# A change to a kernel

A Trainium2 kernel in raw Bass. Each change is traced through the code before it is run; then its result is given, and at the end why.

## The inputs

From the reference program:

~~~python
D_MODEL = 1024
BATCH = 1
SEQ = 128
DEPTH = 1
DEC_BATCH = 1
DEC_SEQ = 512
PAST_LEN = 128
GRID_W = 64
N_FOUR_GROUPS = 4
FOUR_GROUP = 128
FOUR_W = N_FOUR_GROUPS * FOUR_GROUP
N_HEADS = 4
HEAD_K = 128
HEAD_V = 128
HGRN_K_W = N_HEADS * HEAD_K
HGRN_V_W = N_HEADS * HEAD_V
D_FF = 2816
CHUNK = 32
N_MOD = 9
EPS = 1e-6
IN_COLS = FOUR_W + 3 * HGRN_K_W + 2 * HGRN_V_W + 2 * D_MODEL
kernel_name = "hybrid_fnet_hgrn2_macaron_diffusion_step"
_drawn_inputs = setup_inputs
def setup_inputs(seed: int = 0) -> dict:
    key = jax.random.key(seed)
    ks = jax.random.split(key, 17)
    n = jax.random.normal
    f32 = jnp.float32
    return {
        "x_prompt": n(ks[0], (BATCH, SEQ, D_MODEL), f32),
        "x_sample": n(ks[1], (DEC_BATCH, DEC_SEQ, D_MODEL), f32),
        "state_hgrn": 0.5 * n(ks[2], (DEC_BATCH, DEPTH, 2, N_HEADS, HEAD_K, HEAD_V), f32),
        "c": n(ks[3], (DEC_BATCH, D_MODEL), f32),
        "c_ctx": n(ks[4], (D_MODEL,), f32),
        "w_mod": 0.5 * D_MODEL ** -0.5 * n(ks[5], (DEPTH, D_MODEL, N_MOD * D_MODEL), f32),
        "b_mod": 0.01 * n(ks[6], (DEPTH, N_MOD * D_MODEL), f32),
        "norm_pre": 1.0 + 0.05 * n(ks[7], (DEPTH, 3, D_MODEL), f32),
        "norm_post": 1.0 + 0.05 * n(ks[8], (DEPTH, 3, D_MODEL), f32),
        "ffn_w_in": D_MODEL ** -0.5 * n(ks[9], (DEPTH, 2, D_MODEL, 2 * D_FF), f32),
        "ffn_w_out": D_FF ** -0.5 * n(ks[10], (DEPTH, 2, D_FF, D_MODEL), f32),
        "w_in": D_MODEL ** -0.5 * n(ks[11], (DEPTH, D_MODEL, IN_COLS), f32),
        "w_four": FOUR_W ** -0.5 * n(ks[12], (DEPTH, FOUR_W, D_MODEL), f32),
        "hgrn_gain": 1.0 + 0.05 * n(ks[13], (DEPTH, HGRN_V_W), f32),
        "w_hgrn": HGRN_V_W ** -0.5 * n(ks[14], (DEPTH, HGRN_V_W, D_MODEL), f32),
        "w_out": D_MODEL ** -0.5 * n(ks[15], (DEPTH, D_MODEL, D_MODEL), f32),
        "lb_logits": 0.5 * n(ks[16], (DEPTH + 1, 2, HGRN_K_W), f32),
    }
def setup_inputs(seed=0):
    import zlib
    import numpy as np
    out = dict(_drawn_inputs(seed))
    spreads = {}
    factors = {'state_hgrn': 8.0, 'norm_post': 3.451, 'hgrn_gain': 6.248}
    for name, (base, spread) in spreads.items():
        noise = np.random.default_rng([zlib.crc32(name.encode()), seed]).standard_normal(out[name].shape)
        drawn = base * np.exp(spread * noise) if base else spread * noise
        out[name] = __import__('jax').numpy.asarray(drawn.astype(out[name].dtype))
    for name, factor in factors.items():
        out[name] = (out[name] * factor).astype(out[name].dtype)
    return out
~~~

## The kernel

This version passes the check below. Parts that the changes do not touch are left out, as marked.

~~~python
import concourse.bass as bass
from concourse import mybir
P = 128
D = 1024
KT = D // P
CTX, LAT = 128, 512
T = CTX + LAT
HALF = T // 2
QT = T // 4
NCH = T // P
DFF = 2816
FT = DFF // P
# ... lines 13 to 20 left out
u8 = mybir.dt.uint8
ACT = mybir.ActivationFunctionType
# ... lines 23 to 45 stand in the diff
MOD_AFTER = [2, 3, 5]
EARLY_GATES = 3
# ... lines 48 to 59 left out
def plan():
    base, buf, free, order, need, fresh = {}, [], [], [], [], []
    held, landed = {}, {}
    for name, count, ring, again in STAGES:
        base[name] = len(buf)
# ... lines 65 to 83 left out
    base["end"] = len(buf)
    half = FT // 2
    for f in ("0", "1"):
        free[base[f"out{f}A"] + 3] = base[f"out{f}A"] - 1
        free[base[f"out{f}B"] + 1] = base[f"out{f}A"] + half + 5
        free[base[f"out{f}B"] + 2] = base[f"out{f}A"] + half + 9
    for n, k in ((0, 11), (2, 14), (4, 17), (6, 21), (7, 21)):
        free[base["vuA"] + n] = base["out0B"] + half + k // 2
# ... lines 92 to 102 stand in the diff
                       t_const, t_dft, t_mask, y_prompt, y_sample, new_state):
    BASE, BUF, FREE, ORDER, NEED, FRESH = plan()
# ... lines 105 to 108 left out
    def place(name, shape, dtype, at=None):
# ... lines 110 to 112 left out
        if at is None:
# ... lines 114 to 125 left out
    M32 = place("M32", [P, FT, T], fp32, at=mid_at)
    slab_at = [top[0] + 8192 * s for s in range(3)]
    top[0] += 3 * 8192
    TT = [place(f"TT{s}", [P, T], fp32) for s in (0, 1)]
# ... lines 130 to 148 left out
    def slab_buffer(name, at, row=P):
        step = KT * P * 4 if row == P else P * 4
        hi = place(f"{name}_hi", [P, KT, row], fp32r, at=at)
# ... lines 152 to 172 left out
    W = []
    for name, count, _, _ in STAGES:
# ... lines 175 to 220 left out
    T2, T1, T4 = combination("T2", FT), combination("T1", FT + 4), combination("T4", FT + 8)
    T3 = (Hhi[:, 0:KH, HALF:T], Hlo[:, 0:KH, HALF:T])
    T3_IN = [place(f"T3_in{f}", [P, KH, HALF], fp32, at=tile_at(n)) for f, n in enumerate((6, 14))]
    BSUM = [place(f"BSUM{f}", [P, KH, HALF], fp32, at=tile_at(n)) for f, n in enumerate((4, 20))]
    A_P1, A_U2 = TT[0][:, 0:HALF], TT[0][:, HALF:T]
    A_U3, A_C22 = TT[1][:, 0:HALF], TT[1][:, HALF:T]
    A_C12, A_C21 = TT[2][:, 0:HALF], TT[2][:, HALF:T]
# ... lines 228 to 246 left out
    def sem(name):
        if name not in sems:
            sems[name] = nc.alloc_semaphore(name)
        return sems[name]
    raw_full = [sem(f"raw_full{s}") for s in range(13)]
    hi_done, lo_done = sem("hi_done"), sem("lo_done")
    slab_done = sem("slab_done")
# ... lines 254 to 267 left out
    def y_need(b, t, blk):
        grp = int(t > 2)
        if t in (2, 4):
            return slab_done, BASE[out_stage(b, grp)] + (blk + 1) * out_slabs(b)
# ... lines 272 to 278 left out
    def level_ap(tensor, hd, first, tokens, h):
        base = tensor[:, 0, hd % 2, first:first + tokens]
        return bass.AP(base.tensor, base.offset,
# ... lines 282 to 291 stand in the diff
    S_AT = ring_entries()
    def seven_banks(f, p):
        if (f, p) == (0, 0):
            return [bank(n)[:, 0:HALF] for n in (4, 5, 0, 3)]
        sets = (((4, 2, 0, 3), (5, 2, 1, 3)), ((4, 5, 0, 1), (6, 7, 2, 3)))[f]
        return [bank(n)[:, 0:HALF] for n in sets[p % 2]]
# ... lines 298 to 307 left out
    def _(sp):
# ... lines 309 to 315 left out
        def load(i, k0, kn, src):
            if FREE[i] >= 0:
                sp.wait_ge(slab_done, FREE[i] + 1)
            sp.dma_start(W[i][2][:, k0:k0 + kn, :], src).then_inc(raw_full[BUF[i]], 16)
        def load_wide(i, w, k, first_col):
            if FREE[i] >= 0:
                sp.wait_ge(slab_done, FREE[i] + 1)
# ... lines 323 to 331 left out
        def load_pair(first, w, j):
            load(first, 0, KT, w[:, :, j * P:(j + 1) * P])
            load(first + 1, 0, KT, w[:, :, DFF + j * P:DFF + (j + 1) * P])
        def load_gains(b):
            sp.wait_ge(sem("g_out"), 16)
            sp.wait_ge(slab_done, BASE[OUT_A[b]] + (0 if b == 1 else 1))
# ... lines 338 to 365 left out
            load_mod(i)
# ... lines 367 to 378 stand in the diff
        wo0 = ffn_w_out[0, 0].rearrange("(k p) n -> p k n", p=P)
# ... lines 380 to 388 left out
        for hd in range(NH):
            for m, first_col in enumerate((W_IN_Q, W_IN_ZF, W_IN_ZB, W_IN_G)):
# ... lines 391 to 394 left out
        for m, (kind, n) in enumerate(MERGE):
# ... lines 396 to 402 left out
                load(i, 0, KT, wi[:, :, at:at + P])
# ... lines 404 to 413 stand in the diff
        for t in range(NCH - 1):
# ... lines 415 to 423 left out
    def _(pool):
        def subtract(i, k0, k1):
            hi, lo, full = W[i]
            return nc.gpsimd.tensor_tensor(lo[:, k0:k1, :], full[:, k0:k1, :], hi[:, k0:k1, :].bitcast(fp32),
                                           ALU.subtract)
        for i, half in FIRST_LO:
            pool.wait_ge(hi_done, i + 1)
            if half == 0 and i:
                pool.wait_ge(sem("h0_ready"), (1, KT // 2)[i - 1])
            subtract(i, 4 * half, 4 * half + 4).then_inc(sem("first_lo"), 1)
# ... lines 434 to 450 stand in the diff
            low(*(x[:, :, :] for x in s1)).then_inc(sem("seven_lo"), 1)
            pool.wait_ge(sem("seven_hi"), 7 * p + 5)
            low(*(x[:, 0:KH, :] for x in value)).then_inc(sem("seven_lo"), 1)
            pool.wait_ge(sem("seven_hi"), 7 * p + 6)
            low(*(x[:, KH:KT, :] for x in value)).then_inc(sem("seven_lo"), 1)
            pool.wait_ge(sem("seven_hi"), 7 * p + 7)
            low(*(x[:, :, :] for x in s4)).then_inc(sem("seven_lo"), 1)
        for n, i in enumerate(FRESH):
            if n < 3 or i in LO_DVE:
                continue
# ... lines 461 to 467 stand in the diff
                pool.wait_ge(sem("y_sum"), NCH)
            pool.wait_ge(hi_done, n + 1)
            for k in range(0, KT, step):
                m = subtract(i, k, k + step)
            m.then_inc(lo_done, 1)
    @block.tensor
    def _(pe):
        mm = nc.tensor.matmul
        def passes(i, hi, lo):
            return enumerate(((W[i][0], hi), (W[i][0], lo), (W[i][1], hi)))
        def slab_ready(i):
            n = ORDER[i]
            if FRESH[n] in LO_DVE:
                pe.wait_ge(sem("lo_dve"), LO_DVE.index(FRESH[n]) + 1)
            else:
                pe.wait_ge(lo_done, n + 1 - 3 - sum(1 for i in LO_DVE if i < FRESH[n]))
        def slab(i, outs, x, spans, k_of=range(KT), lead=True, tail=True):
            for n, k in enumerate(k_of):
                hi, lo = x[n]
# ... lines 487 to 495 left out
        def wide(i, hi, lo, k, tiles, bank_of, lead, tail, done=None, used_up=True):
# ... lines 497 to 507 left out
            if used_up:
                m.then_inc(slab_done, 1)
# ... lines 510 to 527 left out
        def mod_slab(w, i, first=False):
# ... lines 529 to 601 left out
        def mixer_out():
# ... lines 603 to 619 left out
            for t in GROUP[1]:
                for m in range(2 * n):
# ... lines 622 to 624 left out
                    if (t, m) in ((3, 3), (3, 7), (4, 5)):
# ... lines 626 to 632 stand in the diff
                    pe.wait_ge(sem("u3_done"), n)
                elif grp == 0:
                    pe.wait_ge(sem("hid_b"), n)
                    pe.wait_ge(sem("c21_done"), n)
                elif blk == 0:
                    pe.wait_ge(sem("hid_b"), n)
# ... lines 639 to 651 left out
        def product(out, w, x, add=False):
            for k in range(KH):
                for a, (wk, xk) in enumerate(((w[0], x[0]), (w[0], x[1]), (w[1], x[0]))):
                    m = mm(out, wk[:, k, :], xk[:, k, :], start=not add and k == 0 and a == 0,
                           stop=k == KH - 1 and a == 2, skip_group_check=add)
            return m
        def quadrant(x, k0, k1, c0=None, c1=None):
            if c0 is None:
# ... lines 660 to 662 left out
        b11, b21, b22 = quadrant(H, 0, KH, 0, HALF), quadrant(H, KH, KT, 0, HALF), quadrant(H, KH, KT, HALF, T)
        def seven_products(f, p):
            _, gate, value = seven_slabs(f, p)
# ... lines 666 to 695 stand in the diff
            pe.wait_ge(sem("seven_lo"), 5 * p + 3)
            pe.wait_ge(sem("u2_done"), p + 1)
            if first:
                pe.wait_ge(sem("t3_lo"), f + 1)
            product(y, quadrant(value, 0, KH), T3, True).then_inc(sem("product"), 1)
            pe.wait_ge(sem("seven_lo_dve"), 2 * p + 2)
            pe.wait_ge(sem("p1_copied"), p + 1)
            product(x, quadrant(gate, KH, KT), b21, True).then_inc(slab_done, 1)
            pe.wait_ge(sem("seven_lo"), 5 * p + 4)
            if first:
                pe.wait_ge(sem("t_lo"), 3 * f + 3)
            elif not (f and second):
                pe.wait_ge(sem("c21_done"), back)
            product(v, quadrant(value, KH, KT), T4).then_inc(slab_done, 1)
            pe.wait_ge(sem("seven_lo"), 5 * p + 5)
            pe.wait_ge(sem("c22_done"), p + 1)
            product(z, s4, b22, True).then_inc(sem("product"), 1)
        def first_slab(n, ks):
            pe.wait_ge(sem("first_lo"), FIRST_LO.index((n, ks[-1] // 4)) + 1)
            for k in ks:
                pe.wait_ge(sem("h0_ready"), k + 1)
                hi, lo = h_tiles[k]
# ... lines 718 to 721 left out
            if ks[-1] == KT - 1:
                m.then_inc(slab_done, 1)
# ... lines 724 to 731 left out
        def late_mods(n):
            if n in MOD_AFTER:
                late_mod(MOD_AFTER.index(n))
# ... lines 735 to 741 left out
        first_slab(2, (1, 2, 3))
# ... lines 743 to 749 stand in the diff
                slab(3, both(1), h_tiles, SPAN2).then_inc(slab_done, 1)
                late_mods(3)
            else:
                slab_ready(2 * j)
                pe.wait_ge(sem("gate_ready"), j)
                slab(2 * j, both(0), h_tiles, SPAN2).then_inc(slab_done, 1)
                late_mods(2 * j)
                slab_ready(2 * j + 1)
                pe.wait_ge(sem("hid_ready"), j)
# ... lines 759 to 765 stand in the diff
            if p == last_mod + 1:
# ... lines 767 to 773 left out
        for grp, stage in enumerate(("vuA", "vuB")):
            for m in range(8):
                blk, k = m // 4, 2 * (m % 4)
                if m == 0:
                    pe.wait_ge(sem("h_lo"), 3 if grp == 0 else NCH)
# ... lines 779 to 789 left out
        def quarter(i, pr, part):
# ... lines 791 to 794 left out
            if part == 3:
                m.then_inc(slab_done, 1)
# ... lines 797 to 808 left out
        def level(hd, lev):
            pe.wait_ge(sem("kx_ready"), 7 * hd + lev)
            pe.wait_ge(sem("q_done"), 8 * hd + lev)
            if lev == 1:
                if hd:
                    pe.wait_ge(sem("o_full"), hd)
                else:
                    pe.wait_ge(sem("h_lo"), NCH)
# ... lines 817 to 937 left out
        def branch(m, n):
# ... lines 939 to 950 left out
            slab(i, both(b), [(Ohi[k], Olo[k]) for k in range(NH)], SPAN2, range(NH, KT)).then_inc(slab_done, 1)
        for m, (kind, n) in enumerate(MERGE):
# ... lines 953 to 957 left out
            for part in range(4):
# ... lines 959 to 969 left out
                if m == 4 and part == 2:
# ... lines 971 to 977 stand in the diff
            for u in range(2):
                i = BASE["in1A"] + 2 * j + u
                slab_ready(i)
                if j == 1:
# ... lines 982 to 1000 stand in the diff
        last_slabs()
    @block.scalar
    def _(act):
        A = nc.scalar.activation
        prepared = [0]
        def next_hi():
# ... lines 1007 to 1009 left out
            A(W[i][0], W[i][2], ACT.Copy).then_inc(hi_done, 1)
        def after_slab(i, lag=1):
            act.wait_ge(slab_done, i + 1)
# ... lines 1013 to 1043 left out
        def mod_rows(slabs, rows):
            act.wait_ge(sem("mod_mm"), slabs)
            A(rows[:, :], PP[3][:, 0, :], ACT.Copy).then_inc(sem("modrow"), 1)
        def first_hi(k):
            act.wait_ge(sem("h0_32"), k + 1)
            A(Hhi[:, k, :], HL32[:, k, :], ACT.Copy).then_inc(sem("h0_hi"), 1)
# ... lines 1050 to 1081 left out
        def h_hi(b, t):
            act.wait_ge(sem("h_32"), b * NCH + t + 1)
            act.wait_ge(sem("h_32b"), b * NCH + t + 1)
            A(Hhi[:, :, tile_cols(t)], HL32[:, :, tile_cols(t)], ACT.Copy).then_inc(sem("h_hi"), 1)
# ... lines 1086 to 1092 left out
        def out_group(b, grp):
# ... lines 1094 to 1097 left out
            for m in range(2 * n if (b, grp) != (2, 1) else 2 * n - LAST):
                after_slab(i + m, 2 if grp else 1)
                if m == n - 1:
# ... lines 1101 to 1107 stand in the diff
                if grp == 1 and b == 2 and m in (0, 1, 2):
                    y_std(b, m)
            for t in GROUP[grp]:
                y_square(b, t, 1)
# ... lines 1112 to 1124 stand in the diff
                t, step = m // 6, m % 6
# ... lines 1126 to 1131 left out
                elif t < 3 and step == 5:
                    h_high_half(b, t)
                    h_hi(b, t)
        def mixer_boundary():
            i = BASE["woA"]
# ... lines 1137 to 1181 left out
        def gate_out(n, outs):
            if n:
                act.wait_ge(sem("hid_ready"), n)
            A(outs[0], outs[1], ACT.Silu).then_inc(sem("gate_ready"), 1)
        def late_rows(p):
# ... lines 1187 to 1189 left out
            if p == last_mod + 4:
                act.wait_ge(sem("g_T"), 1)
                A(GROW[:, :], PP[3][0:48, 1, 3 * P:4 * P], ACT.Copy).then_inc(sem("g_rows"), 1)
                act.wait_ge(sem("g_rows"), 1)
                act.dma_start(g_rows, GROW[:, :]).then_inc(sem("g_out"), 16)
        def gate_highs(f, p):
            i, gate, _ = seven_slabs(f, p)
            act.wait_ge(raw_full[BUF[i]], NEED[i])
            for k in (0, KH):
                A(gate[0][:, k:k + KH, :], gate[2][:, k:k + KH, :], ACT.Copy).then_inc(sem("seven_hi"), 1)
# ... lines 1200 to 1206 stand in the diff
            act.wait_ge(sem("s_made"), 4 * p + 3)
            A(value[0][:, 0:KH, :], value[2][:, 0:KH, :], ACT.Copy).then_inc(sem("seven_hi"), 1)
            act.wait_ge(raw_full[BUF[i + 1]], NEED[i + 1])
# ... lines 1210 to 1257 stand in the diff
            after_slab(2 * j + 1)
# ... lines 1259 to 1262 left out
        for grp, stage in enumerate(("vuA", "vuB")):
            for m in range(8):
# ... lines 1265 to 1267 left out
                if m % 4 == 3:
                    blk = m // 4
                    at = (0, 3)[blk] if grp == 0 else (0, 2)[blk] - 3
                    for t in GROUP[grp]:
                        A((VT, UT)[blk][:, t, :], bank(at + t), ACT.Copy).then_inc(sem("vu_out"), 1)
        heads = BASE["heads"]
        def evac_slab(h, m):
            i = heads + 4 * h + m
            act.wait_ge(slab_done, i + 1)
# ... lines 1277 to 1284 left out
        def level_keys(hd, lev):
# ... lines 1286 to 1293 left out
            A(KX[lev % 2][:, :].rearrange("p (b e c) -> p b e c", e=2, c=h), level_ap(KD, hd, 0, T, h),
              ACT.Copy).then_inc(sem("kx_ready"), 1)
# ... lines 1296 to 1312 left out
        def context_states(hd):
# ... lines 1314 to 1317 left out
            A(SO[:, :, :], PP[pr][:, :, 0:P], ACT.Copy).then_inc(sem("so_ready"), 1)
# ... lines 1319 to 1330 left out
        def positions_re(g):
# ... lines 1332 to 1334 left out
            A(VRI[:, 0, :], PP[1][:, 0, 0:NF], ACT.Copy).then_inc(sem("v_re"), 1)
        def channels_im(g):
            act.wait_ge(sem("yf_ready"), g + 1)
            A(VRI[:, 0, :], PP[1][:, 1, 0:NF], ACT.Copy).then_inc(sem("im_moved"), 1)
        load_states(0)
        for h in range(NH):
# ... lines 1341 to 1358 left out
            A(ATN[:, :, :], near(pair_of(h, 0)), ACT.Copy).then_inc(sem("at_start"), 1)
# ... lines 1360 to 1362 left out
        def gate_sigmoid(m, n, pr):
            act.wait_ge(slab_done, merge + m + 1)
# ... lines 1365 to 1373 left out
        def y_high(g):
            act.wait_ge(sem("y_four"), g + 1)
            A(Yhi[g][:, :], YF[:, g, :], ACT.Copy).then_inc(sem("y_hi"), 1)
        def o_high(hd):
            act.wait_ge(sem("o_full"), hd + 1)
            A(Ohi[hd][:, :], GT[:, hd, :], ACT.Copy).then_inc(sem("o_hi"), 1)
        def merged_hi(n):
            act.wait_ge(sem("mg_ready"), n + 1)
            A(MGhi[:, n, :], TT[2][:, :], ACT.Copy).then_inc(sem("mg_hi"), 1)
# ... lines 1383 to 1400 left out
        for m, (kind, n) in enumerate(MERGE):
# ... lines 1402 to 1407 left out
                gate_sigmoid(m, n, int(kind == "gb"))
# ... lines 1409 to 1426 stand in the diff
    @block.vector
    def _(dve):
        V = nc.vector
        chain = [0]
        def link(ins):
            chain[0] += 1
            ins.then_inc(sem("dve_chain"), 1)
            dve.wait_ge(sem("dve_chain"), chain[0])
        V.memset(S2[:, :, :], 0.0).then_inc(sem("s2_zero"), 1)
        V.memset(ones_d[:, :], 1.0 / D).then_inc(sem("ones_set"), 1)
        link(V.memset(SEL[:, :, :], 0.0))
# ... lines 1438 to 1446 left out
        V.tensor_tensor(LB[:, 2, :], VB[:, 12:20], LB[:, 0, :], ALU.subtract).then_inc(sem("lb_max"), 1)
# ... lines 1448 to 1482 left out
        for r in range(2):
# ... lines 1484 to 1488 left out
            for k in ks:
# ... lines 1490 to 1492 left out
                V.tensor_tensor(Hlo[:, k, :], HL32[:, k, :], Hhi[:, k, :].bitcast(fp32), ALU.subtract)\
                    .then_inc(sem("h0_ready"), 1)
# ... lines 1495 to 1499 left out
        def y_gain(b, t, blk):
            dve.wait_ge(sem("g_in"), 32 * (b + 1))
            dve.wait_ge(sem("y_ss"), y_seq(b, t, blk) + 1)
            V.tensor_tensor(YB[:, 4 * blk:4 * blk + 4, tile_cols(t)], quads(bank(y_bank(b, t, blk))),
                            gains_of(t)[:, 4 * blk:4 * blk + 4, :], ALU.mult).then_inc(sem("y_g"), 1)
# ... lines 1505 to 1508 left out
        def x_add(b, t):
# ... lines 1510 to 1512 left out
            V.scalar_tensor_tensor(quads(XTOK[:, t, :]), YB[:, :, tile_cols(t)], ST[:, 4, t:t + 1],
                                   quads(XTOK[:, t, :]), ALU.mult, ALU.add).then_inc(sem("x_new"), 1)
        def x_add_last():
# ... lines 1516 to 1518 left out
            for half in range(2):
                ks, cols = slice(4 * half, 4 * half + 4), slice(half * WIDE, half * WIDE + WIDE)
                V.scalar_tensor_tensor(quads(XTOK[:, 4, cols]), YB[:, ks, tile_cols(4)], ST[:, 4, 4:5],
                                       quads(XTOK[:, 4, cols]), ALU.mult, ALU.add).then_inc(sem("x_last"), 1)
# ... lines 1523 to 1533 left out
        def h_low(b, t):
            dve.wait_ge(sem("h_hi"), b * NCH + t + 1)
            V.tensor_tensor(Hlo[:, :, tile_cols(t)], HL32[:, :, tile_cols(t)], Hhi[:, :, tile_cols(t)].bitcast(fp32),
                            ALU.subtract).then_inc(sem("h_lo"), 1)
        def slab_low(stage, m):
            i = BASE[stage] + m
            assert i in LO_DVE
            hi, lo, full = W[i]
            dve.wait_ge(hi_done, ORDER[i] + 1)
            V.tensor_tensor(lo, full, hi.bitcast(fp32), ALU.subtract).then_inc(sem("lo_dve"), 1)
# ... lines 1544 to 1595 left out
        def whole(k0, c0, out):
# ... lines 1597 to 1607 stand in the diff
            V.tensor_tensor(T1[2][:, :, :], t3[:, :, :], bsum[:, :, :], ALU.subtract).then_inc(sem("t_made"), 1)
            dve.wait_ge(sem("t_made"), 4 * f + 1)
            link(whole(KH, HALF, bsum))
            V.tensor_tensor(T2[2][:, :, :], bsum[:, :, :], T1[2][:, :, :], ALU.subtract).then_inc(sem("t_made"), 1)
            V.tensor_tensor(t3[:, :, :], bsum[:, :, :], t3[:, :, :], ALU.subtract).then_inc(sem("t_made"), 1)
# ... lines 1613 to 1623 stand in the diff
            V.tensor_tensor(s1[2][:, :, :], a21, a22, ALU.add).then_inc(sem("s_made"), 1)
            if third:
                dve.wait_ge(sem("product"), 5 * (p - 2) + 5)
            dve.wait_ge(sem("s_made"), 4 * p + 1)
            V.tensor_tensor(s2[2][:, :, :], s1[2][:, :, :], a11, ALU.subtract).then_inc(sem("s_made"), 1)
            V.tensor_tensor(a21, a11, a21, ALU.subtract).then_inc(sem("s_made"), 1)
# ... lines 1630 to 1636 stand in the diff
            V.tensor_tensor(s4[2][:, :, :], gate[2][:, KH:KT, :], s2[2][:, :, :], ALU.subtract)\
                .then_inc(sem("s_made"), 1)
# ... lines 1639 to 1645 stand in the diff
                .then_inc(sem("seven_lo_dve"), 1)
# ... lines 1647 to 1663 stand in the diff
                .then_inc(sem("mid_split"), 1)
# ... lines 1665 to 1670 left out
            V.memset(LB[:, 0, 0:1], 0.0).then_inc(sem("mod_set"), 2)
# ... lines 1672 to 1681 stand in the diff
                dve.wait_ge(sem("product"), 5 * n + 2)
                if n:
                    dve.wait_ge(sem("c12_done"), n)
# ... lines 1685 to 1691 stand in the diff
                    whole_low(f, 0)
                dve.wait_ge(sem("product"), 5 * n + 4)
# ... lines 1694 to 1696 left out
                dve.wait_ge(sem("u3_done"), n + 1)
# ... lines 1698 to 1724 stand in the diff
            if j == 0:
                token_combinations(0)
            if j == 1:
                first_sums(0, 0)
                last_sum(0, 0)
                lows(0, 0)
# ... lines 1731 to 1743 left out
        def mix_tiles():
# ... lines 1745 to 1750 left out
            V.tensor_tensor(UT[:, 2, :], UM[:, 0, :], UM[:, 1, :], ALU.subtract).then_inc(sem("u_mixed"), 1)
# ... lines 1752 to 1757 left out
        def gated(h, m, dst):
# ... lines 1759 to 1761 left out
            V.tensor_tensor(two(dst), two(TT[0][:, :]), halves(0), ALU.mult).then_inc(sem("tt0_free"), 1)
# ... lines 1763 to 1777 left out
        def scale_queries(hd, lev):
# ... lines 1779 to 1793 left out
            V.tensor_tensor(tot[:, :, :, 0], tot[:, :, :, 0], tot[:, :, :, h], ALU.mult).then_inc(sem("f_done"), 1)
# ... lines 1795 to 1914 left out
        for m, (kind, n) in enumerate(MERGE):
# ... lines 1916 to 1918 left out
            dve.wait_ge(slab_done, BASE["merge"] + m + 1)
# ... lines 1920 to 1949 left out
                h_low(1, t - 1)
# ... lines 1951 to 1972 stand in the diff
_INS = ["x_prompt", "x_sample", "state_hgrn", "c", "c_ctx", "w_mod", "b_mod", "norm_pre", "norm_post", "ffn_w_in",
# ... lines 1974 to 2006 left out
~~~

## The check

Each version is built for the chip and then run in the instruction-level simulator with its race detector on. The run must end, and the outputs must be finite and agree with the reference within bounds. A version can fail by a data race, a semaphore race, a deadlock, NaN or inf, wrong values, a read of memory that it has not written, or a refusal by the build. The simulator fills memory that was never written with NaN and refuses most reads of bytes that still belong to an earlier tile. The race detector takes semaphore waits and drains, with what follows from them, as order. Queue order serves between TensorE's matmuls and transposes, except in the row-tile case below; on another engine it does not order a compute instruction's write after an earlier compute instruction's read, whatever the distance. It also counts as data races, when nothing orders them, two engines on one PSUM bank and 32-partition quadrant, reads included; two matmuls from different row tiles of one tiling mode into one bank and quadrant; and two Pool instructions in which different Q7 cores both read or both write the same 16 partitions, the cores being counted from each operand's start partition. A wait on an engine's compute instruction covers its earlier compute instructions. Most reads of SBUF or PSUM bytes last written under another tensor's name are refused, padding included.

## Change 1, to the kernel above

~~~diff
--- before.py
+++ after.py
@@ -23,23 +23,26 @@
 ALU = mybir.AluOpType
 GROUP = ((0, 1, 2), (3, 4))
 G_COLS = ((0, 384), (384, 640))
-EARLY_PAIRS = 3
-SEVEN = FT - EARLY_PAIRS
+EARLY = (3, 2)
+SEVEN = tuple(FT - e for e in EARLY)
+SEVEN_AT = (0, SEVEN[0])
+SEVEN_END = (SEVEN[0], SEVEN[0] + SEVEN[1])
+HIDDEN = (EARLY[0], EARLY[0] + EARLY[1], EARLY[0] + 2 * EARLY[1])
 KH = KT // 2
 SEVENTHS = ("in0s", "in1s")
 KEEP = [6, 7, 8, 9, 10]
 STAGES = [
-    ("in0", 2 * EARLY_PAIRS, [0, 1, 2, 11, 0, 1], False),
-    ("in0s", 2 * SEVEN, [12, 2, 0, 1], False),
+    ("in0", 2 * EARLY[0], [0, 1, 2, 11, 0, 1], False),
+    ("in0s", 2 * SEVEN[0], [12, 2, 0, 1], False),
     ("out0A", FT, [0, 1, 2, 3], False), ("out0B", FT, [2, 4, 5, 0, 1], False),
     ("vuA", 8, [6, 0, 7, 1, 8, 2, 9, 10], False), ("vuB", 8, [6, 0, 7, 1, 8, 2, 9, 10], True),
     ("heads", 4 * NH, [0, 1, 2], False),
     ("merge", 3 * KT, [1, 2, 0], False),
     ("woA", KT, KEEP[:3] + [1, 2, 0] + KEEP[3:], False),
     ("woB", KT, KEEP[:3] + [1, 2, 0] + KEEP[3:], True),
-    ("in1A", 2 * EARLY_PAIRS, KEEP[:2] + [1, 2, 0] + KEEP[2:3], False),
-    ("in1B", 2 * EARLY_PAIRS, KEEP[:2] + [1, 2, 0] + KEEP[2:3], True),
-    ("in1s", 2 * SEVEN, [12, 9] + [1, 2, 0, 12] * SEVEN, False),
+    ("in1A", 2 * EARLY[1], KEEP[:2] + [1, 2], False),
+    ("in1B", 2 * EARLY[1], KEEP[:2] + [1, 2], True),
+    ("in1s", 2 * SEVEN[1], [12, 9, 0, 8] + [1, 2, 12, 0] * SEVEN[1], False),
     ("out1A", FT, [1, 2, 0, 3], False), ("out1B", FT, [0, 4, 5, 1, 2], False),
 ]
 MOD_ROUNDS = ((0, 2), (1, 3))
@@ -92,11 +95,12 @@
     branch = base["merge"] + MERGE.index(("br", 3))
     for n, after in ((0, branch), (1, branch), (2, branch), (6, base["woA"] - 1), (7, base["woA"] - 1)):
         free[base["woA"] + n] = after
-    for n, after in ((0, base["woA"]), (1, base["woA"] + 1)) + ((5, base["in1A"] - 1),):
+    for n, after in ((0, base["woA"]), (1, base["woA"] + 1)):
         free[base["in1A"] + n] = after
     free[base["in0s"]] = 3
     free[base["in1s"]] = base["in1A"] - 1
     free[base["in1s"] + 1] = base["in1A"] - 1
+    free[base["in1s"] + 3] = base["in1A"] - 1
     return base, buf, free, order, need, fresh
 def hybrid_step_kernel(nc, x_prompt, x_sample, state_hgrn, c, c_ctx, w_mod, b_mod, norm_pre, norm_post,
                        ffn_w_in, ffn_w_out, w_in, w_four, hgrn_gain, w_hgrn, w_out, lb_logits,
@@ -282,10 +286,12 @@
                        [[4 * T, P], [2 * h, tokens // (2 * h)], [2 * T + h, 2], [1, h]])
     def early_bank(grp, j, u):
         return ((4, 0), (6, 2))[grp][j % 2] + u
+    def first_tokens(f):
+        return (T1, T2) if f else (T2, T1)
     def ring_entries():
         s1, s2, s4, spare_one = 0, 1, 2, 3
         entries = []
-        for _ in range(SEVEN):
+        for _ in range(max(SEVEN)):
             entries.append((RING[s1], RING[s2], RING[s4]))
             s1, s2, s4, spare_one = s2, spare_one, s1, s4
         return entries
@@ -367,12 +373,12 @@
         for n in (4, 5):
             load_in0(n)
         next_mod(2)
-        j = EARLY_PAIRS
+        j = EARLY[0]
         load(BASE["in0s"] + 1, 0, KT, w0[:, :, DFF + j * P:DFF + (j + 1) * P])
         sp.wait_ge(sem("mod_mm"), MOD_EARLY + 2)
         load(BASE["in0s"], 0, KT, w0[:, :, j * P:(j + 1) * P])
-        for p in range(1, SEVEN):
-            j = EARLY_PAIRS + p
+        for p in range(1, SEVEN[0]):
+            j = EARLY[0] + p
             load_pair(BASE["in0s"] + 2 * p, w0, j)
             if 2 + p < MOD_LATE:
                 next_mod(2 + p)
@@ -404,10 +410,10 @@
         wo = w_out[0].rearrange("(k p) n -> p k n", p=P)
         load_out(1, 0, wo)
         w1 = ffn_w_in[0, 1].rearrange("(k p) n -> p k n", p=P)
-        for j in range(EARLY_PAIRS):
+        for j in range(EARLY[1]):
             load_pair(BASE["in1A"] + 2 * j, w1, j)
-        for j in range(EARLY_PAIRS, FT):
-            load_pair(BASE["in1s"] + 2 * (j - EARLY_PAIRS), w1, j)
+        for j in range(EARLY[1], FT):
+            load_pair(BASE["in1s"] + 2 * (j - EARLY[1]), w1, j)
         wo1 = ffn_w_out[0, 1].rearrange("(k p) n -> p k n", p=P)
         load_out(2, 0, wo1)
         load_out(2, 1, wo1)
@@ -434,17 +440,17 @@
         def low(hi, lo, full):
             return nc.gpsimd.tensor_tensor(lo, full, hi.bitcast(fp32), ALU.subtract)
         def token_lows(f):
-            for n, x in enumerate((T2, T1)):
+            for n, x in enumerate(first_tokens(f)):
                 pool.wait_ge(sem("t_hi"), 3 * f + n + 1)
                 low(*(y[:, :, :] for y in x)).then_inc(sem("t_lo"), 1)
         def seven_low(f, p):
             _, gate, value = seven_slabs(f, p)
             s1, _, s4 = S_AT[p]
-            p += f * SEVEN
+            p += SEVEN_AT[f]
             pool.wait_ge(sem("s_made"), 4 * p + 3)
             pool.wait_ge(sem("seven_hi"), 7 * p + 1)
             low(*(x[:, 0:KH, :] for x in gate)).then_inc(sem("seven_lo"), 1)
-            if p == f * SEVEN:
+            if p == SEVEN_AT[f]:
                 pool.wait_ge(sem("t_hi"), 3 * f + 3)
                 low(*(y[:, :, :] for y in T4)).then_inc(sem("t_lo"), 1)
             pool.wait_ge(sem("seven_hi"), 7 * p + 4)
@@ -461,7 +467,7 @@
             if i in (BASE["out0A"], BASE["out1A"]):
                 token_lows(int(i == BASE["out1A"]))
             if i in (BASE["out0A"], BASE["out1A"]):
-                for p in range(SEVEN):
+                for p in range(SEVEN[int(i == BASE["out1A"])]):
                     seven_low(int(i == BASE["out1A"]), p)
             step = 2 if BASE["heads"] <= i < BASE["merge"] + 2 * EARLY_GATES else 4
             if i == BASE["vuA"] + 2:
@@ -626,7 +632,7 @@
                         to_features(1, {(3, 3): 1, (3, 7): 2, (4, 5): 3}[t, m])
         def out_banks_free(b, grp, blk):
             if b != 1:
-                n = (b // 2 + 1) * SEVEN
+                n = SEVEN_END[b // 2]
                 if grp == 0 and blk == 0:
                     pe.wait_ge(sem("g_rows"), 1)
                     pe.wait_ge(sem("hid_a"), n)
@@ -666,30 +672,32 @@
             s1, s2, s4 = S_AT[p]
             x, y, z, v = seven_banks(f, p)
             first, second = p == 0, p == 1
-            p += f * SEVEN
+            p += SEVEN_AT[f]
             back = p - f
             pe.wait_ge(sem("seven_lo"), 5 * p + 1)
             if second and f:
-                pe.wait_ge(sem("hid_ready"), 3 * EARLY_PAIRS)
+                pe.wait_ge(sem("hid_ready"), HIDDEN[2])
             elif second:
                 pe.wait_ge(sem("u3_done"), 1)
             elif not first and not second:
                 pe.wait_ge(sem("hid_a"), p - 1)
+            if first and f:
+                pe.wait_ge(sem("gate_ready"), HIDDEN[1])
             product(x, quadrant(gate, 0, KH), b11).then_inc(sem("product"), 1)
             pe.wait_ge(sem("seven_lo_dve"), 2 * p + 1)
             if first:
-                pe.wait_ge(sem("t_lo"), 3 * f + 1)
+                pe.wait_ge(sem("t_lo"), 3 * f + first_tokens(f).index(T2) + 1)
                 if f:
-                    pe.wait_ge(sem("hid_ready"), 2 * EARLY_PAIRS)
+                    pe.wait_ge(sem("hid_ready"), HIDDEN[1])
             elif second and not f:
-                pe.wait_ge(sem("hid_ready"), EARLY_PAIRS)
+                pe.wait_ge(sem("hid_ready"), EARLY[0])
             elif not second:
                 pe.wait_ge(sem("u3_done"), back)
             product(y, s2, T2).then_inc(sem("product"), 1)
             pe.wait_ge(sem("seven_lo"), 5 * p + 2)
             if first:
                 pe.wait_ge(sem("t_lo"), 3 * f + 2)
-                pe.wait_ge(sem("hid_ready"), (1 + f) * EARLY_PAIRS)
+                pe.wait_ge(sem("hid_ready"), HIDDEN[f])
             elif not second:
                 pe.wait_ge(sem("hid_b"), p - 1)
             product(z, s1, T1).then_inc(sem("product"), 1)
@@ -743,7 +751,7 @@
         for n in range(3):
             first_slab(n, range(KT // 2, KT))
         late_mods(2)
-        for j in range(1, EARLY_PAIRS):
+        for j in range(1, EARLY[0]):
             if j == 1:
                 slab_ready(3)
                 pe.wait_ge(sem("hid_ready"), 1)
@@ -759,7 +767,7 @@
                 slab(2 * j + 1, both(1), h_tiles, SPAN2).then_inc(slab_done, 1)
                 late_mods(2 * j + 1)
         last_mod = MOD_LATE - len(MOD_AFTER) - 1
-        for p in range(SEVEN):
+        for p in range(SEVEN[0]):
             seven_products(0, p)
             if p <= last_mod:
                 late_mod(len(MOD_AFTER) + p)
@@ -971,7 +979,7 @@
                     output_spread(last)
         mixer_out()
         pe.wait_ge(sem("h_lo"), NCH + 3)
-        for j in range(EARLY_PAIRS):
+        for j in range(EARLY[1]):
             if j == 0:
                 for done in ("y_ss", "y_g"):
                     pe.wait_ge(sem(done), y_seq(1, 2, 1) + 1)
@@ -982,19 +990,19 @@
                     for done in ("y_ss", "y_g"):
                         pe.wait_ge(sem(done), y_seq(1, 4, 1) + 1)
                 elif j > 1:
-                    pe.wait_ge(sem("hid_ready" if u else "gate_ready"), EARLY_PAIRS + j - 1)
+                    pe.wait_ge(sem("hid_ready" if u else "gate_ready"), HIDDEN[0] + j - 1)
                 slab(i, (bank(early_bank(0, j, u)),), h_tiles, (G_COLS[0],)).then_inc(slab_done, 1)
                 if (j, u) == (0, 1):
                     to_features(1, 4)
         pe.wait_ge(sem("h_lo"), 2 * NCH)
-        for j in range(EARLY_PAIRS):
+        for j in range(EARLY[1]):
             for u in range(2):
                 i = BASE["in1B"] + 2 * j + u
                 slab_ready(i)
                 if j > 1:
-                    pe.wait_ge(sem("hid_ready" if u else "gate_ready"), 2 * EARLY_PAIRS + j - 1)
+                    pe.wait_ge(sem("hid_ready" if u else "gate_ready"), HIDDEN[1] + j - 1)
                 slab(i, (bank(early_bank(1, j, u)),), h_tiles, (G_COLS[1],)).then_inc(slab_done, 1)
-        for p in range(SEVEN):
+        for p in range(SEVEN[1]):
             seven_products(1, p)
         out_group(2, 0, Mlo, Mhi, ("mid_split", FT))
         out_group(2, 1, Mlo, Mhi, None)
@@ -1101,7 +1109,8 @@
                     for t in GROUP[grp]:
                         y_square(b, t, 0)
                 if b != 1 and grp == 0:
-                    for j in range(EARLY_PAIRS + 2 * m + 3, min(FT, EARLY_PAIRS + 2 * m + 5)):
+                    e = EARLY[b // 2]
+                    for j in range(e + 2 * m + 3, min(FT, e + 2 * m + 5)):
                         whole_high(b // 2, j)
                 if grp == 1 and b < 2:
                     first_steps(b, m)
@@ -1112,13 +1121,13 @@
                 if (b, grp) == (2, 1):
                     y_std(b, t)
         def whole_high(f, j):
-            if j < EARLY_PAIRS:
-                act.wait_ge(sem("hid_ready"), (1 + 2 * f) * EARLY_PAIRS)
-                act.wait_ge(sem("product"), 5 * (f + 1) * SEVEN - 3)
+            if j < EARLY[f]:
+                act.wait_ge(sem("hid_ready"), HIDDEN[2 * f])
+                act.wait_ge(sem("product"), 5 * SEVEN_END[f] - 3)
             else:
-                act.wait_ge(sem("product"), 5 * (f + 1) * SEVEN)
-                act.wait_ge(sem("hid_a"), f * SEVEN + j - EARLY_PAIRS + 1)
-                act.wait_ge(sem("hid_b"), f * SEVEN + j - EARLY_PAIRS + 1)
+                act.wait_ge(sem("product"), 5 * SEVEN_END[f])
+                act.wait_ge(sem("hid_a"), SEVEN_AT[f] + j - EARLY[f] + 1)
+                act.wait_ge(sem("hid_b"), SEVEN_AT[f] + j - EARLY[f] + 1)
             A(Mlo[:, j, :], M32[:, j, :], ACT.Copy).then_inc(sem("whole_hi"), 1)
         def first_steps(b, m):
             if b == 0:
@@ -1200,7 +1209,7 @@
         def value_highs(f, p):
             i, _, value = seven_slabs(f, p)
             s1, s2, s4 = S_AT[p]
-            p += f * SEVEN
+            p += SEVEN_AT[f]
             act.wait_ge(sem("s_made"), 4 * p + 2)
             A(s2[0][:, :, :], s2[2][:, :, :], ACT.Copy).then_inc(sem("seven_hi"), 1)
             A(s1[0][:, :, :], s1[2][:, :, :], ACT.Copy).then_inc(sem("seven_hi"), 1)
@@ -1210,48 +1219,48 @@
             A(value[0][:, KH:KT, :], value[2][:, KH:KT, :], ACT.Copy).then_inc(sem("seven_hi"), 1)
             act.wait_ge(sem("s_made"), 4 * p + 4)
             A(s4[0][:, :, :], s4[2][:, :, :], ACT.Copy).then_inc(sem("seven_hi"), 1)
-        def token_highs(f):
-            act.wait_ge(sem("t_made"), 4 * f + 4)
-            for hi, _, whole in (T2, T1, T4):
-                A(hi[:, :, :], whole[:, :, :], ACT.Copy).then_inc(sem("t_hi"), 1)
+        def token_high(f, x):
+            act.wait_ge(sem("t_made"), 4 * f + (1 if x is T1 else 2 if x is T2 else 4))
+            A(x[0][:, :, :], x[2][:, :, :], ACT.Copy).then_inc(sem("t_hi"), 1)
         def second_gate(f, p):
-            act.wait_ge(sem("c12_done"), f * SEVEN + p + 1)
+            act.wait_ge(sem("c12_done"), SEVEN_AT[f] + p + 1)
             A(seven_banks(f, p)[2], A_C12, ACT.Silu).then_inc(sem("gate_b"), 1)
         def seven_gates(f):
             act.wait_ge(slab_done, BASE[SEVENTHS[f]])
             A(T3[0], T3_IN[f][:, :, :], ACT.Copy).then_inc(sem("t3_hi"), 1)
-            for p in range(SEVEN):
+            for p in range(SEVEN[f]):
                 i, _, _ = seven_slabs(f, p)
                 x = seven_banks(f, p)[0]
-                n = f * SEVEN + p
+                n = SEVEN_AT[f] + p
                 if p:
                     second_gate(f, p - 1)
                     act.wait_ge(sem("u3_done"), n)
                 else:
-                    act.wait_ge(sem("hid_ready"), (1 + 2 * f) * EARLY_PAIRS)
+                    act.wait_ge(sem("hid_ready"), HIDDEN[2 * f])
                 act.wait_ge(sem("product"), 5 * n + 1)
                 A(A_P1, x, ACT.Copy).then_inc(sem("p1_copied"), 1)
-                if p + 1 < SEVEN:
+                if p + 1 < SEVEN[f]:
                     gate_highs(f, p + 1)
                     value_highs(f, p + 1)
                 else:
-                    for j in range(EARLY_PAIRS):
+                    for j in range(EARLY[f]):
                         whole_high(f, j)
                 if f == 0:
                     late_rows(p)
                 act.wait_ge(slab_done, i + 1)
                 A(x, x, ACT.Silu).then_inc(sem("gate_a"), 1)
-                if p + 2 >= SEVEN:
+                if p + 2 >= SEVEN[f]:
                     after_slab(i)
                     after_slab(i + 1)
-            second_gate(f, SEVEN - 1)
-            for j in range(EARLY_PAIRS, EARLY_PAIRS + 3):
+            second_gate(f, SEVEN[f] - 1)
+            for j in range(EARLY[f], EARLY[f] + 3):
                 whole_high(f, j)
-        for j in range(EARLY_PAIRS):
+        for j in range(EARLY[0]):
             after_slab(2 * j)
             gate_out(j, (two(TT[0][:, :]), halves(2 if j == 1 else 0)))
             if j == 1:
-                token_highs(0)
+                for x in (T2, T1, T4):
+                    token_high(0, x)
             if j == 2:
                 gate_highs(0, 0)
                 value_highs(0, 0)
@@ -1409,18 +1418,20 @@
         mixer_boundary()
         for stage, grp in (("in1A", 0), ("in1B", 1)):
             c0, c1 = G_COLS[grp]
-            for j in range(EARLY_PAIRS):
-                n = (1 + grp) * EARLY_PAIRS + j
+            for j in range(EARLY[1]):
+                n = HIDDEN[grp] + j
                 after_slab(BASE[stage] + 2 * j)
                 gate_out(n, (TT[0][:, c0:c1], bank(early_bank(grp, j, 0))[:, 0:c1 - c0]))
                 if (grp, j) == (0, 0):
                     h_high_half(1, 4)
                     h_hi(1, 4)
+                if (grp, j) == (0, 1):
+                    token_high(1, T1)
+                    gate_highs(1, 0)
                 if (grp, j) == (1, 0):
-                    token_highs(1)
-                if (grp, j) == (1, 1):
-                    gate_highs(1, 0)
+                    token_high(1, T2)
                     value_highs(1, 0)
+                    token_high(1, T4)
         seven_gates(1)
         out_group(2, 0)
         out_group(2, 1)
@@ -1597,11 +1608,7 @@
             ks, cs = slice(k0, k0 + KH), slice(c0, c0 + HALF)
             return V.tensor_tensor(out[:, :, :], Hhi[:, ks, cs].bitcast(fp32), Hlo[:, ks, cs].bitcast(fp32), ALU.add)
         def token_combinations(f):
-            if f:
-                dve.wait_ge(sem("h_lo"), 2 * NCH)
-                dve.wait_ge(sem("h_hi"), 2 * NCH)
-            else:
-                dve.wait_ge(sem("h0_ready"), KT)
+            dve.wait_ge(sem("h0_ready"), KT)
             t3, bsum = T3_IN[f], BSUM[f]
             whole(0, 0, bsum)
             link(whole(0, HALF, t3))
@@ -1613,11 +1620,32 @@
             dve.wait_ge(sem("t_made"), 4 * f + 3)
             link(whole(KH, 0, bsum))
             V.tensor_tensor(T4[2][:, :, :], T2[2][:, :, :], bsum[:, :, :], ALU.subtract).then_inc(sem("t_made"), 1)
+        def second_tokens_first_half():
+            dve.wait_ge(slab_done, BASE["in1A"])
+            dve.wait_ge(sem("h_lo"), NCH + 3)
+            dve.wait_ge(sem("h_hi"), NCH + 3)
+            whole(0, 0, T1[2])
+            link(whole(KH, 0, T4[2]))
+        def second_tokens_t1_t2():
+            t3, bsum = T3_IN[1], BSUM[1]
+            dve.wait_ge(sem("h_lo"), 2 * NCH)
+            dve.wait_ge(sem("h_hi"), 2 * NCH)
+            link(whole(0, HALF, t3))
+            V.tensor_tensor(T1[2][:, :, :], t3[:, :, :], T1[2][:, :, :], ALU.subtract).then_inc(sem("t_made"), 1)
+            whole(KH, HALF, bsum).then_inc(sem("b22_whole"), 1)
+            dve.wait_ge(sem("t_made"), 5)
+            dve.wait_ge(sem("b22_whole"), 1)
+            V.tensor_tensor(T2[2][:, :, :], bsum[:, :, :], T1[2][:, :, :], ALU.subtract).then_inc(sem("t_made"), 1)
+        def second_tokens_t3_t4():
+            t3, bsum = T3_IN[1], BSUM[1]
+            V.tensor_tensor(t3[:, :, :], bsum[:, :, :], t3[:, :, :], ALU.subtract).then_inc(sem("t_made"), 1)
+            dve.wait_ge(sem("t_made"), 6)
+            V.tensor_tensor(T4[2][:, :, :], T2[2][:, :, :], T4[2][:, :, :], ALU.subtract).then_inc(sem("t_made"), 1)
         def first_sums(f, p):
             i, gate, value = seven_slabs(f, p)
             s1, s2, _ = S_AT[p]
             third = p > 1
-            p += f * SEVEN
+            p += SEVEN_AT[f]
             dve.wait_ge(raw_full[BUF[i]], NEED[i])
             dve.wait_ge(raw_full[BUF[i + 1]], NEED[i + 1])
             a11, a21, a22 = gate[2][:, 0:KH, :], value[2][:, 0:KH, :], value[2][:, KH:KT, :]
@@ -1630,7 +1658,7 @@
         def last_sum(f, p):
             i, gate, _ = seven_slabs(f, p)
             _, s2, s4 = S_AT[p]
-            p += f * SEVEN
+            p += SEVEN_AT[f]
             if p:
                 dve.wait_ge(sem("product"), 5 * (p - 1) + 3)
             dve.wait_ge(sem("s_made"), 4 * p + 2)
@@ -1639,7 +1667,7 @@
         def lows(f, p):
             _, gate, _ = seven_slabs(f, p)
             s2 = S_AT[p][1]
-            p += f * SEVEN
+            p += SEVEN_AT[f]
             dve.wait_ge(sem("s_made"), 4 * p + 4)
             dve.wait_ge(sem("seven_hi"), 7 * p + 3)
             V.tensor_tensor(s2[1][:, :, :], s2[2][:, :, :], s2[0][:, :, :].bitcast(fp32), ALU.subtract)\
@@ -1647,17 +1675,17 @@
             hi, lo, full = (y[:, KH:KT, :] for y in gate)
             V.tensor_tensor(lo, full, hi.bitcast(fp32), ALU.subtract).then_inc(sem("seven_lo_dve"), 1)
         def c12(f, p):
-            z, n = seven_banks(f, p)[2], f * SEVEN + p
+            z, n = seven_banks(f, p)[2], SEVEN_AT[f] + p
             dve.wait_ge(sem("product"), 5 * n + 5)
             dve.wait_ge(sem("u2_done"), n + 1)
             if n:
                 dve.wait_ge(sem("gate_b"), n)
             V.tensor_tensor(A_C12, A_U2, z, ALU.add).then_inc(sem("c12_done"), 1)
         def hidden_b(f, p):
-            z, n = seven_banks(f, p)[2], f * SEVEN + p
+            z, n = seven_banks(f, p)[2], SEVEN_AT[f] + p
             dve.wait_ge(sem("gate_b"), n + 1)
             dve.wait_ge(sem("c22_done"), n + 1)
-            V.tensor_tensor(M32[:, EARLY_PAIRS + p, HALF:T], z, A_C22, ALU.mult).then_inc(sem("hid_b"), 1)
+            V.tensor_tensor(M32[:, EARLY[f] + p, HALF:T], z, A_C22, ALU.mult).then_inc(sem("hid_b"), 1)
         def whole_low(f, j):
             dve.wait_ge(sem("whole_hi"), f * FT + j + 1)
             V.tensor_tensor(Mhi[:, j, :], M32[:, j, :], Mlo[:, j, :].bitcast(fp32), ALU.subtract)\
@@ -1672,10 +1700,10 @@
         def seven_sums(f):
             dve.wait_ge(sem("t3_hi"), f + 1)
             V.tensor_tensor(T3[1], T3_IN[f][:, :, :], T3[0].bitcast(fp32), ALU.subtract).then_inc(sem("t3_lo"), 1)
-            for p in range(SEVEN):
+            for p in range(SEVEN[f]):
                 i, _, _ = seven_slabs(f, p)
                 x, y, z, v = seven_banks(f, p)
-                n = f * SEVEN + p
+                n = SEVEN_AT[f] + p
                 if p:
                     c12(f, p - 1)
                 dve.wait_ge(sem("p1_copied"), n + 1)
@@ -1685,7 +1713,7 @@
                 V.tensor_tensor(A_U2, A_P1, y, ALU.add).then_inc(sem("u2_done"), 1)
                 if p:
                     hidden_b(f, p - 1)
-                if p + 1 < SEVEN:
+                if p + 1 < SEVEN[f]:
                     first_sums(f, p + 1)
                     last_sum(f, p + 1)
                 else:
@@ -1698,27 +1726,25 @@
                 if n:
                     dve.wait_ge(sem("hid_b"), n)
                 V.tensor_tensor(A_C22, A_U3, z, ALU.add).then_inc(sem("c22_done"), 1)
-                if p + 1 < SEVEN:
+                if p + 1 < SEVEN[f]:
                     lows(f, p + 1)
                 else:
-                    whole_low(f, 1)
-                    whole_low(f, 2)
+                    for j in range(1, EARLY[f]):
+                        whole_low(f, j)
                 dve.wait_ge(slab_done, i + 2)
                 if n:
                     dve.wait_ge(sem("hid_a"), n)
                 V.tensor_tensor(A_C21, A_U3, v, ALU.subtract).then_inc(sem("c21_done"), 1)
                 dve.wait_ge(sem("gate_a"), n + 1)
                 dve.wait_ge(sem("c21_done"), n + 1)
-                V.tensor_tensor(M32[:, EARLY_PAIRS + p, 0:HALF], x, A_C21, ALU.mult).then_inc(sem("hid_a"), 1)
+                V.tensor_tensor(M32[:, EARLY[f] + p, 0:HALF], x, A_C21, ALU.mult).then_inc(sem("hid_a"), 1)
                 if f == 0 and p == MOD_LATE - len(MOD_AFTER) + 1:
                     late_vectors()
-            for j in range(3, EARLY_PAIRS):
+            c12(f, SEVEN[f] - 1)
+            hidden_b(f, SEVEN[f] - 1)
+            for j in range(EARLY[f], FT):
                 whole_low(f, j)
-            c12(f, SEVEN - 1)
-            hidden_b(f, SEVEN - 1)
-            for j in range(EARLY_PAIRS, FT):
-                whole_low(f, j)
-        for j in range(EARLY_PAIRS):
+        for j in range(EARLY[0]):
             dve.wait_ge(slab_done, 2 * j + 2)
             dve.wait_ge(sem("gate_ready"), j + 1)
             V.tensor_tensor(two(M32[:, j, :]), two(TT[0][:, :]), halves(1), ALU.mult).then_inc(sem("hid_ready"), 1)
@@ -1951,22 +1977,22 @@
         def early_hidden(grp, j):
             c0, c1 = G_COLS[grp]
             dve.wait_ge(slab_done, BASE[("in1A", "in1B")[grp]] + 2 * j + 2)
-            n = (1 + grp) * EARLY_PAIRS + j
+            n = HIDDEN[grp] + j
             dve.wait_ge(sem("gate_ready"), n + 1)
             V.tensor_tensor(M32[:, j, c0:c1], TT[0][:, c0:c1], bank(early_bank(grp, j, 1))[:, 0:c1 - c0], ALU.mult)\
                 .then_inc(sem("hid_ready"), 1)
+        second_tokens_first_half()
         early_hidden(0, 0)
         h_affine(1, 4)
         h_low(1, 4)
         early_hidden(0, 1)
-        token_combinations(1)
-        early_hidden(0, 2)
+        second_tokens_t1_t2()
         early_hidden(1, 0)
         first_sums(1, 0)
         last_sum(1, 0)
+        second_tokens_t3_t4()
+        lows(1, 0)
         early_hidden(1, 1)
-        lows(1, 0)
-        early_hidden(1, 2)
         seven_sums(1)
         first_group(2)
     block_cm.__exit__(None, None, None)
~~~

### Trace

1. Hunks in order.
 - Constants: EARLY=(3,2), SEVEN=(19,20), SEVEN_AT=(0,19), SEVEN_END=(19,39), HIDDEN=(3,5,7). STAGES in1A/in1B shrink to 4 slabs on buffers 6,7,1,2. in1s has 40 slabs on 12,9,0,8, then 1,2,12,0 repeating.
 - plan: `free[in1A+5]` goes, `free[in1s+3]` comes.
 - `first_tokens`; `ring_entries` with 20 entries; SP loops; Pool order of T1/T2 lows.
 - PE: `out_banks_free`, waits in `seven_products`, early loops of two pairs.
 - ACT: `whole_high`, `token_high`, order around in1A/in1B.
 - DVE: second feed-forward token sums split into three functions, new semaphore `b22_whole`, `lows(1,0)` earlier.

2. Buffers and loads. Pairs in in1s: p=0 on (12,9), p=1 on (0,8), p=2 on (1,2), p=3 on (12,0), ..., p=18 on (1,2), p=19 on (12,0). The ring list has 4+80 entries, enough for 40. Buffers 1 and 2 are held by in1B+2 and in1B+3, so in1s+4 and +5 are gated there if the left-out part of `plan` takes the last user, as its ring design suggests. Buffer 8 carries the same gate, in1A-1, that in1A+5 had. Buffer 0 was in1A+4 and is now in1s+2, last used by woB+5. SP issues in1s+0..3 before the first load that waits for in1B, so it cannot block a slab that in1A/in1B need.

3. Could buffer 8, now alive through p=1, overlay a RING slot or a token sum? Its address is in left-out lines. Before the change it was a live slab through in1B, alongside the T1/T2/T4 sums and buffers 9 and 12. RING[3] is first written for p=1, so that overlap cannot be excluded from the printed lines. Nothing printed shows one; this remains open at low weight.

4. Early PSUM banks. `early_bank` gives grp 0: j=0 on 4,5 and j=1 on 0,1; grp 1: j=0 on 6,7 and j=1 on 2,3. With two pairs the `j > 1` waits never run; no bank repeats, so none is needed among these slabs. The f=1 sets are p=0 on 4,5,0,1 and p=1 on 6,7,2,3.
 - x of p=0 on bank 4: ACT reads it for gate number 4; `pe.wait_ge(sem("gate_ready"), HIDDEN[1])` asks for 5.
 - y on bank 5: DVE's multiply makes `hid_ready` 4; the wait asks for 5.
 - z on 0 and v on 1: `hid_ready` 5 covers grp 0, j=1, including the ACT read before it.
 - p=1 waits `HIDDEN[2]`=7 before x on bank 6, which covers 7, 2 and 3 too.
 The Trainium skill's PSUM page demands ordering by bank and quadrant; these waits supply it.

5. Middle and last trips for f=1. At p=2, n=21, back=20: x waits hid_a 20, y waits u3_done 20, z waits hid_b 20, v waits c21_done 20. Each is the event of n=19, the preceding user of that bank set. At p=19, n=38, the same formulas give 37 and name n=36. Product totals are 5*39=195, and `whole_high` for j<2 waits 192, the second (T2) product of n=38. Hidden tiles run 2..21, inside FT=22. S_AT has index 19. These close.

6. Token arithmetic. Old: T1=b12-b11, T2=b22-T1, t3=b22-b12, T4=T2-b21. New: T1[2] first holds b11 and T4[2] first holds b21. Then T1=t3-T1[2], T2=bsum-T1, t3=bsum-t3, T4=T2-T4[2]. Same values. In-place operands have identical start and pattern, so no shifted overlap arises.

7. Vector-to-Vector ordering. The Trainium skill's VectorE page says the pipeline drain does not make a read after a write safe.
 - `whole(0, 0, T1[2])` has no increment, but `link(whole(KH, 0, T4[2]))` follows and is waited for, covering it.
 - t3 is linked before T1 reads it.
 - T2 waits t_made 5 and b22_whole 1, covering both inputs.
 - The in-place t3 write follows t_made 5 (T1, its reader, finished) and b22_whole 1 (its other input).
 - T4 waits t_made 6 for T2; its own b21 is linked.
 No pair is left open.

8. Are the first-half sums early? They read columns 0..319 of H. `h_lo` and `h_hi` at NCH+3 cover tokens 0..383. h_affine and h_low for tile 4 work on columns 512..639. `slab_done` at BASE["in1A"] means all wo slabs are consumed, so mixer operands that PE read there are dead. What else shares T1[2]'s or T4[2]'s bytes is left out. PE reaches that slab count without the later DVE work, so the wait cannot cycle.

9. Semaphore numbers. t_made for f=1: T1 5, T2 6, t3 7, T4 8. `token_high` waits 5, 6 and 8. ACT order T1,T2,T4 gives t_hi 4,5,6; Pool takes (T1,T2) at 4,5, then T4 at 6. t_lo is T1 4, T2 5, T4 6. PE's y product needs T2: index in (T1,T2) is 1, so 3+1+1=5. T1's product waits 5, above its 4; T4 waits 6. For f=0 the order (T2,T1) gives 1 and 2, as before. `index` compares tuples of distinct tensors, which should be unequal.

10. T3 handling. `seven_gates(1)` reads T3_IN[1] without its own t_made wait. ACT passed t_made 8 in `token_high(1, T4)`, so t3 at 7 is finished. Overwriting Hhi's b12 follows slab_done BASE["in1s"] and the completed sums. DVE's later T3_IN read follows t3_hi, hence also t_made 8.

11. Deadlock around the boundary. DVE: hidden(0,0), tile 4, hidden(0,1), T1/T2, hidden(1,0), first_sums, last_sum, t3/T4, lows, hidden(1,1). ACT: gate 3, h_hi, gate 4, T1 hi, gate_highs, gate 5, T2 hi, value_highs, T4 hi, gate 6.
 - T2 hi needs t_made 6, made before hidden(1,0).
 - value_highs needs s_made 4*19+2 to +4, from first_sums and last_sum, which need only gate 5 (gate_ready 6).
 - `lows(1, 0)` needs seven_hi 7*19+3, from value_highs' first copy.
 - T4 hi needs t_made 8, which precedes lows.
 - gate 6 waits hid_ready 6 from hidden(1,0).
 The graph is acyclic.

12. Hi prefetch at the end. out1A reuses buffers 1,2,0. Buffer 0 frees only with slab 39 (p=19's value), and ACT's `after_slab(38)` might already ask for it. PE's last v product depends on seven_lo, t_lo and c21_done of n=36, and on work ACT issued earlier, not on ACT past gate_a. It progresses. in0s also ends with its last value slab on a buffer that out0A takes third.

13. Splitting the hidden tiles. f=1 ACT copies j=0,1, then 2,3,4, then 5,6 at m=0, and up to 21 at m=8. DVE lowers 0, then 1, then 2..21 in the same order. The removed range(3,3) was empty. `out_banks_free` uses 19 and 39, the final hid counts.

14. Weighing: no printed fault was found. The riskiest new access is PE's overwrite of bank 4 at p=0, closed by `pe.wait_ge(sem("gate_ready"), HIDDEN[1])`. The remaining uncertainty is unseen placement: buffer 8 during p=1, and the earlier T1/T4 writes; an overlap there would be a data race or a foreign read. The forecast is a pass.

Verdict before the run: it passes the check (chance of passing: 82 in 100).

### Result

The version failed with a data race.

~~~text
RaceCondition: Single-core race (core 0)
READ(T2_in_214) without proper synchronization with prior op WRITE(T2_lo_213) which is Pool instruction #18, but this READ is only synchronized with Pool instructions through #10.
Prior Instruction I-900 :  PL TensorTensor wait:S[t_hi]>=1 out=[dt.float32r@T2_lo_213_set:[[1280, 128], [1, 1280]]] in=[dt.float32@T2_in_214_set:[[1280, 128], [1, 1280]], dt.float32@T2_hi_212_set:[[1280, 128], [1, 1280]]] op=AluOpType.subtract  update:S[t_lo]++1
Current Instruction I-13679 : DVE TensorTensor wait:S[dve_chain]>=18 out=[dt.float32@T4_in_220_set:[[1280, 128], [1, 1280]]] in=[dt.float32@T2_in_214_set:[[1280, 128], [1, 1280]], dt.float32@BSUM0_223_set:[[1280, 128], [1, 1280]]] op=AluOpType.subtract  update:S[t_made]++1
~~~

## Trying a fix

The message sets the DVE read of T2_in_214 in `T4[2] = T2[2] - bsum` of `token_combinations(0)` (I-13679) against Pool's write of T2_lo_213 (I-900, waiting `t_hi` 1). The conflict shows that lo and in share bytes; the placement is left out. `token_highs` waited `t_made` 4, after every sum. Now `token_high` starts T2 at 2, `t_hi` becomes 1, and Pool overwrites T2 while T4, counted 4, still reads it. The new `4 * f + (1 if x is T1 else 2 if x is T2 else 4)` sets it off. The same slip stands at T1 for f=1: hi starts at 5, yet the T2 sum, counted 6, reads T1. Pool must follow the last DVE reader: `4 * f + 2` for T1, `4 * f + 4` for T2. Waiting there leaves the early ACT copies, which only read, in place.

~~~diff
--- before.py
+++ after.py
@@ -443,4 +443,5 @@
             for n, x in enumerate(first_tokens(f)):
                 pool.wait_ge(sem("t_hi"), 3 * f + n + 1)
+                pool.wait_ge(sem("t_made"), 4 * f + (2 if x is T1 else 4))
                 low(*(y[:, :, :] for y in x)).then_inc(sem("t_lo"), 1)
         def seven_low(f, p):
~~~

Pool then overwrites T1 and T2 only after the sums that read them, in both feed-forwards. No count changes. DVE reaches `t_made` 4 and 8 through printed lines that need no token low or seven low from Pool, so no cycle appears. T4 is read by no other sum. The remaining risk is a second fault hidden by the first: the placement of buffer 8 beside the ring, or the earlier writes of T1 and T4 over mixer data. Passing remains likelier. Chance of passing: 75 in 100.

The patched version passed the check.

The pass confirms the repair in the simulator; the patched version was not run on a chip. It cures the overwrite: 2 and 4 are the counts of the last reading sums, so no threshold asks for more than the last reader. For f=0 the wait of T1 adds nothing, because Pool has already waited for 4 at T2. No run tested the f=1 half alone. T2's low in f=1 loses its possible overlap with `first_sums(1, 0)`, `last_sum(1, 0)` and t3. The forecast's "printed lines that need no token low or seven low from Pool" is false: `last_sum(1, 0)` waits `product` 93, which follows lows of f=0, and `h_affine` is left out. Those lows belong to the earlier feed-forward, so this wait closes no cycle.

## Why change 1 failed

A sum tensor that is split in place is free for the low only when its last reader has finished, not when it has been made. The rule comes from the check's demand for semaphore order between engines. The removed `token_highs` protected these lines in both feed-forwards: no `t_hi` rose before the fourth `t_made` of its feed-forward, and every low waits for a `t_hi`.

The results on a chip could be wrong too. The Trainium skill's page "Trainium Architecture — The Big Picture" calls unsynchronised access to one memory a real hazard; a T4 built from the residual would be wrong. How often timing would show it is not run.

The trace in hindsight. Step 9 went wrong. It checked "`token_high` waits 5, 6 and 8" only against the writes that make each sum, and for f=0 checked only the `t_lo` order. It never asked who still reads a sum after it is made, though the removed `token_highs` line shows the 4 that had covered this.

Step 7 treated Vector-to-Vector pairs only, and step 11 only cycles; neither set Pool's in-place low against later DVE reads. Step 11 is also false where it says that `first_sums` and `last_sum` "need only gate 5": `first_sums(1, 0)` waits for the loads of its two slabs, and `last_sum(1, 0)` waits for `product` 93. That slip did not cause the failure.

`combination` is left out, but the sharing could be inferred. T3_IN and BSUM tensors of 5120 bytes stand at tiles 6 and 4, which fits a 2560-byte tile. T2, T1 and T4 stand four tiles apart, likely 10240 bytes, room for two such tensors and not three.

Steps 3, 8 and 14 left doubt on buffer 8 and the early T1/T4 writes. The patched version leaves both as the change made them, and it passed.

To carry over. When a change lowers one shared "all made" wait to a threshold per tensor, list every later reader of each tensor, and check that an in-place hi/lo split on another engine cannot overwrite it before the last of them.
